# A change to a kernel

A Trainium2 kernel in Tile. Each change is traced through the code before it is run; then its result is given, and at the end why.

## The inputs

From the reference program:

~~~python
D_MODEL = 1024
BATCH = 1
SEQ = 512
DEPTH = 1
POOL_WINDOWS = (2, 4, 8, 16)
POOL_GROUPS = len(POOL_WINDOWS)
POOL_GROUP_DIM = D_MODEL // 16
POOL_WIDTH = POOL_GROUPS * POOL_GROUP_DIM
ATTN_PATTERNS = ((128, 1), (512, 4), (2048, 16))
N_ATTN_GROUPS = len(ATTN_PATTERNS)
HEAD_DIM = 64
HEADS_PER_GROUP = 4
N_ATTN_HEADS = N_ATTN_GROUPS * HEADS_PER_GROUP
ATTN_WIDTH = N_ATTN_HEADS * HEAD_DIM
ATTN_OUT_WIDTH = HEADS_PER_GROUP * HEAD_DIM
ROPE_THETA = 10000.0
BLOCK = 128
N_BRANCHES = 2
IN_WIDTH = POOL_WIDTH + 3 * ATTN_WIDTH + N_BRANCHES * D_MODEL
D_FF = ((8 * D_MODEL // 3 + 255) // 256) * 256
N_MOD = 9
EPS = 1e-6
kernel_name = "hybrid_pool_dilated_attn_macaron_block"
_drawn_inputs = setup_inputs
def setup_inputs(seed: int = 0) -> dict:
    key = jax.random.key(seed)
    ks = jax.random.split(key, 20)
    f32 = jnp.float32
    def lin(k, shape, fan_in, scale=1.0):
        return jax.random.normal(k, shape, f32) * (scale * fan_in ** -0.5)
    def gain(k, shape):
        return 1.0 + 0.05 * jax.random.normal(k, shape, f32)
    x = jax.random.normal(ks[0], (BATCH, SEQ, D_MODEL), f32)
    c = jax.random.normal(ks[1], (BATCH, D_MODEL), f32)
    offset = jax.random.randint(ks[2], (BATCH, 1), 0, 1024, dtype=jnp.int32)
    positions = (jnp.arange(SEQ, dtype=jnp.int32)[None, :] + offset).astype(jnp.int32)
    return {
        "x": x,
        "c": c,
        "positions": positions,
        "w_ada": lin(ks[3], (DEPTH, D_MODEL, N_MOD * D_MODEL), D_MODEL, 0.5),
        "b_ada": 0.02 * jax.random.normal(ks[4], (DEPTH, N_MOD * D_MODEL), f32),
        "g_norm_ffn1": gain(ks[5], (DEPTH, D_MODEL)),
        "w_ffn1_in": lin(ks[6], (DEPTH, D_MODEL, 2 * D_FF), D_MODEL),
        "w_ffn1_out": lin(ks[7], (DEPTH, D_FF, D_MODEL), D_FF),
        "g_norm_mix": gain(ks[8], (DEPTH, D_MODEL)),
        "w_in": lin(ks[9], (DEPTH, D_MODEL, IN_WIDTH), D_MODEL),
        "w_pool": lin(ks[10], (DEPTH, POOL_GROUPS, POOL_GROUP_DIM, POOL_GROUP_DIM), POOL_GROUP_DIM),
        "pool_scale": 1.0 + 0.1 * jax.random.normal(ks[11], (DEPTH, POOL_WIDTH), f32),
        "w_pool_branch": lin(ks[12], (DEPTH, POOL_WIDTH, D_MODEL), POOL_WIDTH),
        "w_attn_branch": lin(ks[13], (DEPTH, ATTN_OUT_WIDTH, D_MODEL), ATTN_OUT_WIDTH),
        "w_out": lin(ks[14], (DEPTH, D_MODEL, D_MODEL), D_MODEL),
        "g_norm_ffn2": gain(ks[15], (DEPTH, D_MODEL)),
        "w_ffn2_in": lin(ks[16], (DEPTH, D_MODEL, 2 * D_FF), D_MODEL),
        "w_ffn2_out": lin(ks[17], (DEPTH, D_FF, D_MODEL), D_FF),
        "g_final": gain(ks[18], (D_MODEL,)),
    }
def setup_inputs(seed=0):
    import zlib
    import numpy as np
    out = dict(_drawn_inputs(seed))
    spreads = {}
    factors = {'b_ada': 3.467,
     'g_norm_ffn1': 6.783,
     'g_norm_mix': 6.995,
     'pool_scale': 3.797,
     'g_norm_ffn2': 7.656}
    for name, (base, spread) in spreads.items():
        noise = np.random.default_rng([zlib.crc32(name.encode()), seed]).standard_normal(out[name].shape)
        drawn = base * np.exp(spread * noise) if base else spread * noise
        out[name] = __import__('jax').numpy.asarray(drawn.astype(out[name].dtype))
    for name, factor in factors.items():
        out[name] = (out[name] * factor).astype(out[name].dtype)
    return out
~~~

## The kernel

This version passes the check below. Parts that the changes do not touch are left out, as marked.

~~~python
from contextlib import ExitStack
import numpy as np
import concourse.bass as bass
import concourse.tile as tile
from concourse import mybir
F32 = mybir.dt.float32
F32R = mybir.dt.float32r
I32 = mybir.dt.int32
AF = mybir.ActivationFunctionType
OP = mybir.AluOpType
P = 128
T = 512
HT = 256
D = 1024
KT = 8
# ... lines 16 to 39 left out
def _blocks(w, c0, c1, j):
    rows = (w[:D // 2], w[D // 2:])
# ... lines 42 to 93 left out
NH = 6
# ... lines 95 to 99 left out
def chunk_widths():
    outs = [D] * (KT // 2 * (len(PARTS) - 1)) + [(FT - PARTS[-1][0]) * P] * KT
    f1 = [2 * FIRST * P] * KT + [D] * (2 * (FT - FIRST)), outs
    mix = [D] * 24 + [4 * P] * 2 + ([D] * 4 + [4 * P] * 2) * (KT // 2 - 1) + [D] * KT
    return f1, mix, ([D] * (2 * FT), outs)
class Kernel:
# ... lines 106 to 108 left out
    def plan(self):
# ... lines 110 to 117 left out
        f1i, f1o, mx, f2i, f2o = self.chunks
        self.loads, self.order, self.last = [], [], {}
        self.shifted = set()
        def plain(recs):
            for r in recs:
                n = len(self.loads)
                self.loads.append(r)
                self.last[n] = len(self.order)
                self.order.append((r[2], n, ("raw", n), None))
        def blocks(recs):
# ... lines 128 to 132 left out
            for need, src, make in ((0, r11, None), (1, x0, (x0, r12, r11)), (2, x1, (x1, r22, x0)), (3, r21, None),
                                    (3, r12, (r12, r22, r12)), (3, r22, None), (3, x0, (x0, r21, x1))):
                for j, x in enumerate((r11, r12, r22, r21)):
                    if x == src or (make and x in make):
                        self.last[n + j] = len(self.order)
                self.order.append((D, n + need, src, make))
# ... lines 139 to 170 left out
        self.pos, self.held, self.retired, self.half = 0, None, [], None
        self.small, self.smalls = None, []
        self.at, self.start, self.top = {}, {}, 0
# ... lines 174 to 176 left out
    def fetch(self, n=None):
        n = len(self.order) - 1 if n is None else min(n, len(self.order) - 1)
        while self.fetched <= self.order[n][1]:
            i = self.fetched
            name, off, w = self.loads[i]
            free = self.small if self.small is not None and w <= T else self.free
# ... lines 183 to 202 left out
    def room(self, i, held):
        w, u, at, pieces = self.order[i][0], self.unit(i), self.top, []
# ... lines 205 to 215 left out
        low = min((self.start[j] for j in range(held, i)), default=self.top)
        return (pieces, at) if at - low <= RING else None
# ... lines 218 to 221 left out
    def split_hi(self):
        held = max(self.pos - 1, 0) if self.held is None else self.held
# ... lines 224 to 229 left out
        if got is None:
            assert i >= self.pos, "no room"
            return False
        self.start[i] = self.top
        self.at[i], self.top = got
        self.fetch(i)
        assert self.fetched > self.order[i][1], "no buffer"
# ... lines 237 to 244 left out
        for y, x in parts:
            self.nc.scalar.activation(self.hi[:, y], r[:, x], AF.Copy)
# ... lines 247 to 250 left out
    def split_lo(self):
# ... lines 252 to 254 left out
        for y, x in parts:
            self.nc.vector.tensor_tensor(self.lo[:, y], r[:, x], self.hi[:, y], op=OP.subtract)
# ... lines 257 to 259 left out
        for n in [n for n in self.buf if self.last[n] == i]:
            b = self.buf.pop(n)
            if not any(b is x for x in self.retired):
                (self.small if any(b is x for x in self.smalls) else self.free).append(b)
    def look(self, ahead=3):
        if self.held is not None:
# ... lines 266 to 268 left out
    def take(self):
        i = self.pos
        self.split(i)
        assert self.done > i
        self.pos += 1
        u, res = self.unit(i), []
        for o, c in self.at[i]:
            for x in range(o, o + c.stop - c.start, u):
                res.append((self.hi[:, x:x + u], self.lo[:, x:x + u]))
        return res
    def mm3(self, ps, hi, lo, uh, ul, start, stop):
        M = self.nc.tensor.matmul
        M(ps, hi, uh, start=start, stop=False)
        M(ps, hi, ul, start=False, stop=False)
        M(ps, lo, uh, start=False, stop=stop)
    def settle(self, bank, hi, uh):
        self.nc.tensor.matmul(bank[:, :HT - SHIFT], hi, uh[:, SHIFT:HT], start=True, stop=True, skip_group_check=True)
    def nb(self):
        b = self.banks[self.bi % len(self.banks)]
        self.bi += 1
        return b
    def ada_fetch(self, j, n=1):
        t = self.ada_free.pop(0) if self.ada_free is not None else self.adaw.tile([P, D], F32, name="ada")
        for c in np.split(np.arange(D), n):
            c = slice(c[0], c[-1] + 1)
            self.nc.sync.dma_start(t[:, c], self.a["wada"][j * P:(j + 1) * P, c])
        self.adat[j] = t
    def ada_do(self, j, n=1, between=None):
        t, mod = self.adat.pop(j), self.mod[:, j:j + 1]
        for i in range(n):
            c = slice(i * D // n, (i + 1) * D // n)
            o = self.part if i else mod
            self.nc.vector.scalar_tensor_tensor(t[:, c], t[:, c], 1.0, self.cond[:, c], op0=OP.mult, op1=OP.mult,
                                                accum_out=o)
            if i:
# ... lines 304 to 310 stand in the diff
        m = self.mod[:, j0:j1]
        nc.vector.tensor_tensor(m, m, v[:, j0:j1], op=OP.add)
        if which == "scale":
            nc.vector.scalar_tensor_tensor(m, m, 1.0, g, op0=OP.add, op1=OP.mult)
        elif which == "half":
            nc.vector.tensor_scalar(m, m, 0.5, None, op0=OP.mult)
    def bg(self):
        if self.ada_next >= self.ada_stop:
            return
        self.bg_fetch()
        self.ada_do(self.ada_next)
        self.ada_next += 1
        self.bg_fetch()
        s, k = divmod(self.ada_next, 8)
        if k == 0:
            s -= 1
            kind = ("shift", "scale", None)[s % 3]
            if s % 3 == 2:
                kind = "gate" if s == 5 else "half"
            self.ada_fin(kind, 8 * s, 8 * s + 8, self.g(s // 3))
    def bg_fetch(self):
        while self.ada_ahead < min(self.ada_stop, self.ada_next + self.ada_depth) and self.ada_free != []:
# ... lines 333 to 336 left out
    def sumsq(self, m, src):
# ... lines 338 to 343 left out
        return lambda: nc.vector.tensor_tensor(self.acc, self.acc, s, op=OP.add)
    def stats_t(self, bank, hs, parts=None, between=None):
# ... lines 346 to 352 left out
        self.nc.scalar.activation(r, bank[:, c], AF.Sqrt, bias=self.eps, scale=1.0 / D)
# ... lines 354 to 356 left out
    def spread(self, bank, hs):
# ... lines 358 to 383 left out
    def norm_b(self, n, k, hs, t):
        S = self.mod[:, 24 * n + k:24 * n + k + 1]
        self.nc.vector.scalar_tensor_tensor(self.UL[k][:, hs], t[:, hs], S, self.UH[k][:, hs],
                                            op0=OP.add, op1=OP.subtract)
# ... lines 388 to 399 left out
    def tail_step(self, m, hs, bank, gate, s):
        Hm = self.H[m][:, hs]
        self.nc.vector.scalar_tensor_tensor(Hm, bank[:, hs], gate[:, m:m + 1], Hm, op0=OP.mult, op1=OP.add)
        self.nc.scalar.activation(s, Hm, AF.Square)
    def out_tail(self, ms, ksrc, gate, nxt, squares):
        nc = self.nc
        tiles, starts, put = {}, {}, []
        A, Bh = slice(0, HT), slice(HT, T)
        step = None
        self.held = self.pos
        for h, hs in enumerate((A, Bh)):
            for m in ms:
# ... lines 412 to 423 left out
                for i, (hi, lo, uh, ul) in enumerate(ks):
                    if h == 1 and m == ms[1] and i == 3:
                        self.stats_t(self.B[6], A)
                    if h == 1 and m == ms[2] and i == 1:
                        self.spread(self.B[6], A)
                        step = self.norm_steps(nxt, A)
                        step(0)
                    self.mm3(bank[:, hs], hi, lo, uh[:, hs], ul[:, hs], i == 0, i == len(ks) - 1)
# ... lines 432 to 439 left out
                put.append(lambda s=s, hs=hs: nc.vector.tensor_tensor(self.acc[:, hs], self.acc[:, hs], s, op=OP.add))
# ... lines 441 to 444 left out
    def out_end(self, ms, ksrc, gate):
        nc = self.nc
        v, g = nc.vector, nc.gpsimd
        tiles = {}
        A, Bh = slice(0, HT), slice(HT, T)
        rA, rB = self.B[6], self.B[7]
        self.held = self.pos
# ... lines 452 to 458 left out
        for h, hs in enumerate((A, Bh)):
            for m in ms:
# ... lines 461 to 469 left out
                for i, (hi, lo, uh, ul) in enumerate(tiles[m]):
                    if h and m == ms[1] and i == n // 2:
                        self.stats_t(rA, A)
                    if h and m == ms[2] and i == n // 2:
                        self.spread(rA, A)
# ... lines 475 to 479 left out
                    self.mm3(bank[:, hs], hi, lo, uh[:, hs], ul[:, hs], i == 0, i == n - 1)
# ... lines 481 to 490 left out
                v.tensor_tensor(self.acc[:, hs], self.acc[:, hs], s, op=OP.add)
# ... lines 492 to 496 left out
        def warm(n):
            for _ in range(n):
# ... lines 499 to 502 left out
        self.spread(rB, Bh)
        rC = self.nb()
        self.spread(rC, Bh)
        nc.scalar.activation(self.R[:, Bh], rC[:, Bh], AF.Copy)
        for e, j, queue in ((v, 0, nc.sync), (v, 3, nc.scalar), (v, 4, nc.sync), (v, 5, nc.scalar), (g, 1, nc.sync),
                            (v, 6, nc.scalar), (v, 7, nc.sync), (g, 2, nc.scalar)):
            final(e, j, Bh, self.R if e is g else rB)
            store(j, j + 1, Bh, queue)
    def head(self, n, banks, table):
        nc = self.nc
        A, Bh = slice(0, HT), slice(HT, T)
        self.held = self.pos
        stepA, stepB = self.stepA, self.norm_steps(n, Bh)
        w = [self.take() for _ in banks]
        both, late = list(range(4)), (0, 1, 2)
        steps = [(k, late) for k in range(4)] + [(k, (3,)) for k in range(4)] + [(k, both) for k in range(4, KT)]
        for h, hs in enumerate((A, Bh)):
            for i, (k, which) in enumerate(steps if h == 0 else [(k, both) for k in range(KT)]):
                if h == 0:
# ... lines 522 to 525 left out
                    if i == 8:
                        self.spread(self.B[7], Bh)
# ... lines 528 to 536 left out
        self.held = None
# ... lines 538 to 562 left out
    def u_steps(self, n):
        nc, v = self.nc, self.nc.vector
        (a11, a12), (a21, a22) = self.U4
        def add(o, x, y, op):
# ... lines 567 to 572 left out
        def whole(u, k):
            x = slice(k, k + 4)
            hi, lo = (y.rearrange("p (k t) -> p k t", k=KT)[:, x, :HT] for y in (self.UHv, self.ULv))
            return lambda: v.tensor_tensor(u.rearrange("p (k t) -> p k t", k=4), hi, lo, op=OP.add)
        adds = [add(a22, a21, a22, OP.add), add(a21, a11, a21, OP.subtract), add(a11, a22, a11, OP.subtract),
                add(a12, a12, a11, OP.subtract)]
        return ([whole(a11, 0), whole(a12, 4)] if n else []) + adds, [split(2, a21), split(1, a11), split(0, a22), split(3, a12)]
# ... lines 580 to 587 left out
    def product(self, bank, u, start, extra=0):
# ... lines 589 to 592 left out
        for p in range(2):
            o = bank[:, p * HT:(p + 1) * HT]
            for k in range(4):
                (hi, lo), (uh, ul) = w[4 * p + k], u[k]
                M(o, hi, uh, start=start and p == 0 and k == 0, stop=False, skip_group_check=True)
                M(o, hi, ul, start=False, stop=False, skip_group_check=True)
                M(o, lo, uh, start=False, stop=k == 3, skip_group_check=True)
    def duo(self, j, first, last, extra):
# ... lines 601 to 619 left out
        def high():
            copy(self.HHall[:, j % NH * T:(j % NH + 2) * T], c)
        def low():
            x = slice(j % NH * T, (j % NH + 2) * T)
            v.tensor_tensor(self.HLall[:, x], c, self.HHall[:, x], op=OP.subtract)
        for i, (bank, u, start) in enumerate(((A, blk(lo4, T1), True), (B, S[0], True), (A, S[1], False),
                                              (C, blk(hi4, T1), False), (A, S[2], False), (B, S[3], False),
                                              (A, blk(hi4, T2), False))):
            if i == 6:
                v.tensor_tensor(q(c)[:, :, 1, :], r(u3), r(p5), op=OP.add)
# ... lines 630 to 645 left out
            elif i == 6:
                silu(1, A)
                v.tensor_tensor(q(c)[:, :, 0, :], r(B), r(u2), op=OP.add)
        if last:
            mult()
            high()
            low()
        else:
            self.later(1, mult)
            self.later(2, high)
            self.later(2, low)
    def ffn2(self):
        self.put, self.now = [], 0
        bk = [self.nb() for _ in range(4)]
        self.head(2, bk, AF.Silu)
        adds, (s2, s1, s0, last) = self.u_steps(2)
        self.todo = adds[:3] + [s0[0], adds[3], s0[1], s2[0], adds[4], s2[1], s1[0], adds[5], s1[1]]
        do = lambda n: [self.todo.pop(0)() for _ in range(n)]
# ... lines 664 to 671 left out
        self.ffn(2, 4, lambda: [f() for f in last])
# ... lines 673 to 675 left out
    def open_ffn(self):
# ... lines 677 to 680 left out
        self.Xall = xp.tile([P, 4 * D], F32, name="X")
        a11, a21, a12, a22 = (self.Xall[:, i * D:(i + 1) * D] for i in range(4))
# ... lines 683 to 692 left out
    def ffn(self, n, j, last=None):
        nc, v = self.nc, self.nc.vector
        gate = self.mod[:, 24 * n + 16:24 * n + 24]
        def beside():
            if n == 0:
                self.bg()
                if part == 0:
                    self.bg()
        for part, (k0, k1) in enumerate(PARTS):
            tail = part + 1 == len(PARTS)
            extra = 1
            while j < pairs_before(n, part):
# ... lines 705 to 707 left out
                else:
                    self.duo(j, last, tail and j + 2 == FT, extra)
                    last, extra = None, 0
                    j += 2
            if n == 0:
                last = self.beside_out(part) or last
            nk = k1 - k0
            hk = [(self.HH[k % NH], self.HL[k % NH]) for k in range(k0, k1)]
            if not tail:
                for m in range(0, KT, 2):
# ... lines 718 to 720 left out
                    for ka, kb in ((0, nk - 1), (nk - 1, nk)) if m == 0 else ():
                        for i in range(2):
                            for k in range(ka, kb):
                                self.mm3(bs[i], *w[nk * i + k], *hk[k], k == 0, k == nk - 1)
                    for i, b in enumerate(bs):
                        for k in range(nk if m else 0):
                            self.mm3(b, *w[nk * i + k], *hk[k], k == 0, k == nk - 1)
                        v.scalar_tensor_tensor(self.H[m + i], b, gate[:, m + i:m + i + 1], self.H[m + i],
                                               op0=OP.mult, op1=OP.add)
                        if n == 0 and part:
                            self.later((6, 13)[i], self.bg) if m + 2 == KT else self.bg()
# ... lines 732 to 735 left out
            def ks(m):
                w = self.take()
                self.split_hi()
                return [(hi, lo, *hk[k]) for k, (hi, lo) in enumerate(w)]
            self.look()
            if n == 2:
                self.sums.close()
# ... lines 743 to 751 left out
            for m in range(3 if n else 4):
# ... lines 753 to 756 left out
                v.scalar_tensor_tensor(self.H[m], bs[m], gate[:, m:m + 1], self.H[m], op0=OP.mult, op1=OP.add)
                add = self.sumsq(m, self.H[m])
# ... lines 759 to 761 left out
                add()
# ... lines 763 to 769 left out
    def beside_out(self, part):
        if part == 0:
            assert not self.adat
            self.ada_pool.close()
            self.ada_free, self.ada_stop = [self.cs, self.AR], 48
            self.bg_fetch()
            self.sums = self.open_sums()
            self.todo, last = self.splits[:3], self.splits[3]
            self.ready = False
            self.todo.append(self.more)
            return last
        if part == len(PARTS) - 1:
            assert self.ada_next == 48 and not self.adat, self.ada_next
            self.ada_free = None
            self.retired = self.rawx
            self.free = [b for b in self.free if not any(b is x for x in self.rawx)]
            assert not self.todo
            self.trig_spread()
        if part == 2:
            self.todo = self.trig()
    def mix_sums(self, x, slots):
        nc, v = self.nc, self.nc.vector
        b, H, L = self.cs, {}, {}
        def whole(o, k, h):
            hi, lo = (y.rearrange("p (k t) -> p k t", k=KT)[:, k:k + 4, h * HT:(h + 1) * HT] for y in (self.UHv, self.ULv))
            v.tensor_tensor(o.rearrange("p (k t) -> p k t", k=4), hi, lo, op=OP.add)
        def hi(i):
            H[i] = slots[i][0]()
            nc.scalar.activation(H[i], x[i], AF.Copy)
        def lo(i):
            L[i] = slots[i][1]()
# ... lines 801 to 815 stand in the diff
        ang, n, r, cs = (self.tr[:, i * P:i * P + w] for i, w in ((0, P), (1, P), (2, P), (3, 2 * P)))
        for q in range(4):
            nc.sync.dma_start(self.pi[32 * q:32 * q + 32], bass.AP(tensor=pos.tensor, offset=pos.offset + q * P,
                                                                   ap=[[0, 32], [1, P]]))
        magic = 1.5 * 2.0 ** 23
        lim = float(np.nextafter(np.float32(np.pi), np.float32(0)))
        todo = [lambda: v.tensor_copy(ang, self.pi),
                lambda: v.tensor_scalar(ang, ang, self.invf, None, op0=OP.mult),
                lambda: v.tensor_scalar(n, ang, 1.0 / TWO_PI, None, op0=OP.mult),
                lambda: v.tensor_scalar(n, n, magic, None, op0=OP.add),
                lambda: v.tensor_scalar(n, n, -magic, None, op0=OP.add)]
        src = ang
        for c in _cw_parts():
            todo.append(lambda c=c, src=src: v.scalar_tensor_tensor(r, n, -c, src, op0=OP.mult, op1=OP.add))
            src = r
        todo.append(lambda: v.tensor_scalar(r, r, lim, -lim, op0=OP.min, op1=OP.max))
        def sines():
            nc.scalar.activation(cs[:, :P], r, AF.Abs)
            nc.scalar.activation(cs[:, :P], cs[:, :P], AF.Sin, bias=self.hpi, scale=-1.0)
            nc.scalar.activation(cs[:, P:], r, AF.Sin)
        def store():
            for q in range(4):
                nc.sync.dma_start(self.scr2.rearrange("f (s q t) -> f s q t", s=2, q=4)[:, :, q, :],
                                  cs[32 * q:32 * q + 32].rearrange("f (s t) -> f s t", s=2))
        return todo + [sines, lambda: None, store]
    def trig_spread(self):
        for b in range(4):
            self.nc.sync.dma_start(self.cs[32 * b:32 * b + 32], self.scr2)
# ... lines 844 to 851 left out
        by = lambda x: x.rearrange("p (i c) -> p c i", c=classes)
        nc.vector.tensor_tensor(dst[:, hp * T:hp * T + T].rearrange("p (c i) -> p c i", c=classes), by(bank), by(self.cos),
                                op=OP.mult)
    def rope_b(self, dst, hp, classes, w):
# ... lines 856 to 858 left out
        v.tensor_tensor(d, d, w.rearrange("p (i c) -> p c i", c=classes), op=OP.add)
    def mm_tile(self, hooks=()):
        hooks = dict(hooks)
        self.look()
        w = self.take()
        b = self.nb()
        for k in range(KT):
            for f in hooks.get(k, ()):
                f()
            self.mm3(b, *w[k], self.UH[k], self.UL[k], k == 0, k == KT - 1)
        return b
# ... lines 870 to 872 left out
    def at_scores(self, u):
# ... lines 874 to 876 left out
        for i, g in enumerate(gs):
            for h in range(2):
                rows = slice(64 * h, 64 * h + 64)
                q, k = (x[g][rows, hp * T:hp * T + T] for x in (self.qt, self.kt))
# ... lines 881 to 884 left out
                S = self.bS[h][:, 2 * P * hp:2 * P * hp + 2 * P]
                nc.tensor.matmul(S[:, o], q[:, toks], k[:, ks], start=True, stop=True, skip_group_check=True)
    def at_exp(self, u):
# ... lines 888 to 897 left out
        for h in range(2):
            cs = slice(h * 256 + c0, h * 256 + 256)
            S = self.bS[h][:, 2 * P * hp + c0:2 * P * hp + 2 * P]
            nc.vector.tensor_tensor_reduce(p[:, cs], S, mask[:, c0:], 1.0, 3.0 * NEG, op0=OP.add, op1=OP.max,
                                           accum_out=mx[:, h:h + 1])
        nc.vector.tensor_scalar(nb, mx, -0.125, None, op0=OP.mult)
        for h in range(2):
            cs = slice(h * 256 + c0, h * 256 + 256)
            nc.scalar.activation(p[:, cs], p[:, cs], AF.Exp, bias=nb[:, h:h + 1], scale=0.125,
# ... lines 907 to 924 left out
    def at_values(self, u):
# ... lines 926 to 928 left out
        for j in range(first, 2):
            for h in range(2):
                hc = 64 * (2 * hp + h)
                x = self.v23[:, n, 256 * j + hc:256 * j + hc + 64] if kind else self.v1[:, n - 1 + j, hc:hc + 64]
# ... lines 933 to 938 left out
    def at_swap(self):
# ... lines 940 to 942 left out
    def at_merge(self):
# ... lines 944 to 955 left out
        v.tensor_tensor(d1, d1, d2, op=OP.add)
# ... lines 957 to 959 left out
    def at_fT(self, bank):
        nc, v = self.nc, self.nc.vector
        for n in range(4):
            nc.tensor.matmul(bank[:8, n * P:n * P + P], self.f[:, n, :], self.ident, start=True, stop=True,
                             skip_group_check=True)
        nc.scalar.activation(self.fT[:8], bank[:8], AF.Copy)
        v.tensor_tensor(self.fT[32:40], bank[:8], self.fT[:8], op=OP.subtract)
    def at_spread(self, banks):
        for i, b in enumerate(banks):
            hp, w = i // 2, i % 2
            self.nc.tensor.matmul(b, self.sel[:, (4 * w + 2 * hp) * 64:(4 * w + 2 * hp + 2) * 64], self.fT, start=True,
                                  stop=True)
    def at_y(self, banks):
        nc, v = self.nc, self.nc.vector
        for hp in range(2):
# ... lines 975 to 977 left out
            v.tensor_tensor(x, x, y, op=OP.add)
            nc.scalar.activation(self.YH[hp], x, AF.Copy)
            v.tensor_tensor(self.YL[hp], x, self.YH[hp], op=OP.subtract)
    def pool_diff(self, t, bank):
        nc, g = self.nc, self.nc.gpsimd
        w0 = POOL_W[2 * t]
        p, a, b = (self.scratch(i) for i in range(3))
        if t:
            p = self.v23.rearrange("p c f -> p (c f)")[:, 2 * T:2 * T + 528]
        d = self.kt[0][:, T * t:T * t + T]
        g.memset(p[:, :16], 0.0)
        nc.scalar.activation(p[:, 16:], bank, AF.Copy)
        src, w, bufs = p, 1, [a, b]
        have = {}
        while w < 2 * w0:
            rows = slice(0, P) if 2 * w <= w0 else slice(64, P)
            o = bufs[0] if src is not bufs[0] else bufs[1]
            g.tensor_tensor(o[rows, 2 * w - 1:], src[rows, 2 * w - 1:], src[rows, w - 1:528 - w], op=OP.add)
            src, w = o, 2 * w
            have[w] = o
        for half, w in ((0, w0), (1, 2 * w0)):
            rows = slice(64 * half, 64 * half + 64)
            s = have[w]
            ic = self.icnt[rows, 16 * t:16 * t + 16]
            g.tensor_scalar(d[rows, 16:], s[rows, 32:], 1.0 / w, None, op0=OP.mult)
# ... lines 1003 to 1010 stand in the diff
                rows = slice(64 * r, 64 * r + 64)
                nc.tensor.matmul(banks[r][64 * t:64 * t + 64], self.wpool[rows, t * P + 64 * r:t * P + 64 * r + 64],
                                 self.pd[t][rows], start=True, stop=True, skip_group_check=True)
        for r, b in enumerate(banks):
            sc = self.vecs[:, 104 + r:105 + r]
            nc.scalar.activation(self.PH[r], b, AF.Copy, scale=sc)
            nc.vector.scalar_tensor_tensor(self.PL[r], b, sc, self.PH[r], op0=OP.mult, op1=OP.subtract)
    def mix(self):
        nc, tc = self.nc, self.tc
        v, M = nc.vector, nc.tensor.matmul
        self.prob, self.probT, self.pd = {}, {}, {}
        self.ready = False
# ... lines 1023 to 1030 stand in the diff
            self.qt = [ma.tile([P, 2 * T], F32, name=f"q{g}") for g in range(3)]
            self.kt = [ma.tile([P, 2 * T], F32, name=f"k{g}") for g in range(3)]
            self.v1 = ma.tile([P, D], F32, name="v1").rearrange("p (n f) -> p n f", n=4)
            self.v23 = ma.tile([P, 4, T], F32, name="v23")
            self.o1 = ma.tile([P, 2, T], F32, name="o1")
            self.o23 = self.qt[0].rearrange("p (a t) -> p a t", a=2)
            self.st, self.stn, self.f = (self.stp.tile([P, 4, 8], F32, name=x) for x in ("st", "stn", "f"))
            self.fT, self.sel = (self.stp.tile([64, T], F32R, name=x) for x in ("fT", "sel"))
            self.m1, self.l1 = (self.stp.tile([P, 16], F32, name=x) for x in ("m1", "l1"))
            masks = ma.tile([P, 3 * P], F32, name="masks")
            nc.sync.dma_start(masks, self.a["cst"][:, 163:547])
            self.mask = [masks[:, :256], masks[:, 128:]]
            self.wpool = ma.tile([P, 2 * P], F32, name="wpool")
# ... lines 1044 to 1050 stand in the diff
            for i in range(4):
                self.rope_a(bk[i], *to[i], 1, self.v23[:, i, :], sw[i])
            free = [b for b in self.B if b not in bk]
            self.banks, self.bi = free[:3], 0
            self.bS, self.bT, self.bO = bk[:2], bk[2:], free[3]
            self.look(1)
            self.held = self.pos
            w = self.take() + self.take()
            self.look(2)
            for n in range(4):
                if n:
                    self.split(self.pos + n - 1)
                    self.fetch()
                b = self.nb()
                ts = slice(n * P, n * P + P)
                for k in range(KT):
                    hi, lo = w[k]
                    M(b[:, :256], self.UH[k][:, ts], hi, start=k == 0, stop=False)
                    M(b[:, :256], self.UH[k][:, ts], lo, start=False, stop=False)
                    M(b[:, :256], self.UL[k][:, ts], hi, start=False, stop=k == KT - 1)
# ... lines 1071 to 1080 stand in the diff
                sc, old = pipe
                todo = [(self.at_values, old), (self.at_turn, sc), (lambda f: f(), between), (self.at_scores, new),
                        (self.at_exp, new)]
                h = {5: [lambda f=f, u=u: f(u) for f, us in todo for u in us]}
                for k, f in extra:
                    h.setdefault(k, []).append(f)
                pipe[0], pipe[1] = list(new), sc
                return h
            todo = [x for n in range(4) for x in ([(0, n, hp) for hp in range(2)], [])]
            rest = []
            for g in (1, 2):
                for dst in (self.qt[g], self.kt[g]):
                    for hp in range(2):
                        b = self.mm_tile(hooks(todo.pop(0), rest + [(7, self.bg)]))
                        rt = [self.scratch(2 * i + hp)[:, :T] for i in range(2)]
                        self.rope_a(b, dst, hp, 4, *rt)
                        rest = [(6, lambda dst=dst, hp=hp, w=rt[1]: self.rope_b(dst, hp, 4, w))]
            g23 = [[(1, c, hp) for hp in range(2)] for c in range(4)]
            uc = {}
            def by_class(c):
                uc[c] = (ma if c % 2 else mp).tile([P, D], F32R, name="v1" if c % 2 else "uc")
                nc.scalar.activation(uc[c].rearrange("p (k i) -> p k i", k=KT),
# ... lines 1103 to 1128 stand in the diff
                        f()
                    (hi, lo), uh = w[k], uc[c][:, k * P:k * P + P]
                    M(b, uh, hi, start=k == 0, stop=False)
                    M(b, uh, lo, start=False, stop=False)
                    M(b, self.UL[k][:, c::4], hi, start=False, stop=k == KT - 1)
                    if k == 4:
                        self.split(self.pos + c)
# ... lines 1136 to 1151 stand in the diff
        self.merge_out(gates, last, ma)
        outer.close()
    def gate_duo(self, s, c, p5, last, rest):
        nc, v = self.nc, self.nc.vector
        copy = lambda o, x: nc.scalar.activation(o, x, AF.Copy)
        T1, T2 = slice(0, HT), slice(HT, T)
        blk = lambda ks, t: [(self.UH[k][:, t], self.UL[k][:, t]) for k in ks]
        lo4, hi4 = range(4), range(4, 8)
        S = lambda i: [tuple(x[:, k * HT:(k + 1) * HT] for x in self.S[i]) for k in range(4)] if i < 3 else blk(lo4, T2)
        A, B, C = self.nb(), self.nb(), self.nb()
        q = lambda x, h: x.rearrange("p (j h t) -> p j h t", j=2, h=2)[:, :, h, :]
        r = lambda x: x.rearrange("p (j t) -> p j t", j=2)
        sig = lambda o, x: nc.scalar.activation(o, x, AF.Sigmoid)
        for i, (bank, u, start) in enumerate(((A, lambda: blk(lo4, T1), True), (B, lambda: S(0), True),
                                              (A, lambda: S(1), False), (C, lambda: blk(hi4, T1), False),
                                              (A, lambda: S(2), False), (B, lambda: S(3), False),
                                              (A, lambda: blk(hi4, T2), False))):
            if i == 6:
                v.tensor_tensor(q(c, 1), q(c, 1), r(p5), op=OP.add)
# ... lines 1171 to 1174 left out
            if i == 0:
                copy(C, A)
                if last:
                    last()
# ... lines 1179 to 1187 left out
            elif i == 6:
                sig(q(s, 1), r(A))
                v.tensor_tensor(q(c, 0), r(B), q(c, 0), op=OP.add)
        sig(c, c)
    def merge_out(self, ready, last, ma):
        nc, tc = self.nc, self.tc
        v = nc.vector
        with tc.tile_pool(name="mg", bufs=1) as mg:
            sc = [mg.tile([P, 2 * T], F32, name=x) for x in ("gs", "gc")]
            p5, raw = mg.tile([P, T], F32, name="p5"), mg.tile([P, D], F32, name="raw")
# ... lines 1198 to 1200 left out
            self.X, self.retired = [self.AR, self.cs], []
# ... lines 1202 to 1207 left out
            def branch(m):
# ... lines 1209 to 1214 left out
                for b, xh, xl, o in ((pb, self.PH, self.PL, 0), (ab, self.YH, self.YL, 2)):
                    for k in range(2):
                        self.mm3(b, *w[o + k], xh[k], xl[k], k == 0, k == 1)
                def merge():
                    v.tensor_tensor(gp, gp, pb, op=OP.mult)
                    v.tensor_tensor(ga, ga, ab, op=OP.mult)
                    v.tensor_tensor(gp, gp, ga, op=OP.add)
# ... lines 1222 to 1229 left out
            do = lambda n=1: [rest.pop(0)() for _ in range(n)]
            place(tile_of(ma, "q1"), 6)
            place(tile_of(ma, "k1"), 7)
            for j in MERGED[::2]:
                if j < 6:
                    if j == 4:
                        self.retired = [raw]
                        self.free = [b for b in self.free if b is not raw]
                    self.gate_duo(*sc, p5, last, do)
                    last = None
                for m in (j, j + 1):
                    if m < 4:
                        place(tile_of(*((ma, "q0"), (ma, "o1"), (mg, "m3"), (ma, "q2"))[m]), m)
                    elif m == 4:
                        place(tile_of(ma, "v23", 4), 4, 5)
                    branch(m)
            self.ready = False
            self.ada_free, self.ada_stop, self.ada_depth = [ma.tile([P, D], F32, name=x) for x in ("k0", "k2", "v1")], 72, 2
# ... lines 1248 to 1250 left out
                self.look()
                w = self.take()
                return [(*w[k], MH[k], ML[k]) for k in MERGED]
            kl = [ks(0)]
            do(2)
            kl.append(ks(1))
            do()
            bs = [self.nb(), self.nb()]
            for ka, kb in ((0, KT - 1), (KT - 1, KT)):
                for m in range(2):
                    for k in range(ka, kb):
                        self.mm3(bs[m], *kl[m][k], k == 0, k == KT - 1)
            for m in range(5):
                if m > 1:
                    bs.append(self.nb())
                    for k, x in enumerate(ks(m)):
# ... lines 1267 to 1274 stand in the diff
            self.banks, self.bi = self.B[:6], 0
            self.out_tail((5, 6, 7), ks, gate, 2, lambda m: sc[m % 2][:, m // 6 * T:(m // 6 + 1) * T])
    def build(self):
        nc, tc, ctx, a = self.nc, self.tc, self.ctx, self.a
        ctx.enter_context(tc.manual_schedule())
        per = ctx.enter_context(tc.tile_pool(name="per", bufs=1))
        self.tp = ctx.enter_context(tc.tile_pool(name="tp", bufs=3))
        psum = ctx.enter_context(tc.tile_pool(name="psum", bufs=1, space=bass.MemoryType.PSUM))
        self.plan()
        tl = lambda n, w, dt=F32: per.tile([P, w], dt, name=n)
        self.free = [tl(f"raw{i}", CW) for i in range(3)]
        self.hi, self.lo = tl("whi", RING, F32R), tl("wlo", RING, F32R)
        self.vecs = tl("vecs", 106)
        self.Hall = tl("H", KT * T)
        self.H = [self.Hall[:, k * T:(k + 1) * T] for k in range(KT)]
        tl("pad0", 16)
# ... lines 1291 to 1294 left out
        self.UH, self.UL = ([x[:, k * T:(k + 1) * T] for k in range(KT)] for x in (self.UHv, self.ULv))
        self.AR = tl("AR", 2 * T)
        self.acc, self.R = self.AR[:, :T], self.AR[:, T:]
        self.mod, self.part = tl("mod", 72), tl("part", 1)
        self.hpi, self.r4 = tl("hpi", 1), tl("r4", 4)
        self.cond = tl("cond", D)
        self.ones = tl("ones", P)
        self.invf, self.sign, self.icnt, self.ident = cst[:, 0:1], cst[:, 1:2], cst[:, 3:35], cst[:, 35:163]
        self.cst = cst
        self.cs = tl("cs", 2 * T)
        self.cos, self.sin = self.cs[:, :T], self.cs[:, T:]
        tl("pad", 32)
        self.tr, self.pi = tl("tr", 5 * P), tl("pi", P, I32)
        self.B = [psum.tile([P, T], F32, name=f"bank{i}") for i in range(8)]
        self.banks, self.bi = self.B[:6], 0
        self.adat = {}
        self.todo = []
# ... lines 1312 to 1318 stand in the diff
            self.put, self.now = [], 0
            self.startup()
            self.ffn(0, FIRST)
            self.sums.close()
        self.mix()
        with self.open_ffn() as self.f2:
            self.sums, self.retired = self.open_sums(), []
            self.ffn2()
    def startup(self):
        nc, a = self.nc, self.a
        v, M = nc.vector, nc.tensor.matmul
        def warm(n, x):
            for _ in range(n):
                M(self.B[5][:, :P], self.ones, x[:, :P], start=True, stop=True)
        nc.scalar.preload_act_table(AF.Silu)
        v.memset(self.ones, 1.0)
# ... lines 1335 to 1340 left out
        for k in range(0, KT, 2):
            two = slice(k * T, (k + 2) * T)
            nc.sync.dma_start(self.Hall[:, two], a["xT"][:, two])
# ... lines 1344 to 1357 left out
        def part(s, first, last):
            for n in range(4):
                M(self.B[7][:, n * P:(n + 1) * P], s[:, n * P:(n + 1) * P], self.ones, start=first and n == 0, stop=last,
                  skip_group_check=True)
        acc = [self.acc, self.R]
        for k in range(KT):
# ... lines 1364 to 1367 left out
            elif k > 1:
                a2 = acc[2 if k == 7 else k % 2]
                v.tensor_tensor(a2, a2, s, op=OP.add)
# ... lines 1371 to 1374 left out
        nc.scalar.activation(self.r4, self.B[7][:, ::P], AF.Sqrt, bias=self.eps, scale=1.0 / D)
# ... lines 1376 to 1382 left out
        v.scalar_tensor_tensor(b1, b1, 1.0, g, op0=OP.add, op1=OP.mult)
        self.ada_fin("shift", 0, 1)
        def scale(k):
            m = self.mod[:, 8 + k:9 + k]
            v.scalar_tensor_tensor(m, m, g[:, k:k + 1], b1[:, k:k + 1], op0=OP.mult, op1=OP.add)
# ... lines 1388 to 1400 left out
        for k in range(KT):
# ... lines 1402 to 1417 left out
            for (hi, lo), b in zip(w, banks):
                M(b, hi, self.UH[k], start=k == 0, stop=False)
            for (hi, lo), b in zip(w, banks):
                M(b, hi, self.UL[k], start=False, stop=False)
            for (hi, lo), b in zip(w, banks):
                M(b, lo, self.UH[k], start=False, stop=k == KT - 1)
        self.ada_next = self.ada_ahead = 16
        self.ada_stop = 24
# ... lines 1426 to 1473 left out
def kernel(**inputs):
# ... lines 1475 to 1480 left out
    out = nc.dram_tensor("out_0_dram", (D, T), F32, kind="ExternalOutput").ap()
# ... lines 1482 to 1485 left out
~~~

## The check

Each version is built for the chip and then run in the instruction-level simulator with its race detector on. The run must end, and the outputs must be finite and agree with the reference within bounds. A version can fail by a data race, a semaphore race, a deadlock, NaN or inf, wrong values, a read of memory that it has not written, or a refusal by the build. The simulator fills memory that was never written with NaN and refuses most reads of bytes that still belong to an earlier tile. Tile gives a tile its slot at its first write; tiles of one tag take their slots in the order in which the code first writes them, while other ready work may be reordered; a deadlock over slots is found when the kernel is built.

## Change 1, to the kernel above

~~~diff
--- before.py
+++ after.py
@@ -304,7 +304,7 @@
                 self.nc.vector.tensor_tensor(mod, mod, o, op=OP.add)
             elif between:
                 between()
-        if self.ada_free is not None and not any(t is x for x in self.ada_gone):
+        if self.ada_free is not None:
             self.ada_free.append(t)
     def ada_fin(self, which, j0, j1, g=None):
         nc, v = self.nc, self.vecs
@@ -801,15 +801,15 @@
             v.tensor_tensor(L[i], x[i], H[i], op=OP.subtract)
         sub = lambda o, y, z: v.tensor_tensor(o, y, z, op=OP.subtract)
         def last():
-            u = x[0].rearrange("p (k t) -> p k t", k=4)
+            u = x[3].rearrange("p (k t) -> p k t", k=4)
             nc.scalar.activation(self.S[3][0], u, AF.Copy)
             sub(self.S[3][1], u, self.S[3][0])
             self.S[:3] = [[H[i], L[i]] for i in range(3)]
         self.S = [None] * 3 + [[y.rearrange("p (k t) -> p k t", k=KT)[:, :4, HT:] for y in (self.UHv, self.ULv)]]
-        return [lambda: whole(b, 0, 1), lambda: whole(x[0], 4, 1),
-                lambda: (v.tensor_tensor(x[0], x[0], b, op=OP.add), hi(0)), lambda: whole(x[1], 0, 0),
-                lambda: sub(x[2], x[1], b), lambda: (sub(x[1], x[0], x[1]), lo(0)),
-                lambda: (hi(2), whole(x[0], 4, 0)), lambda: (hi(1), sub(x[0], x[0], x[1])), lambda: lo(2), lambda: lo(1)], last
+        return [lambda: whole(b, 0, 1), lambda: whole(x[0], 4, 1), lambda: v.tensor_tensor(x[0], x[0], b, op=OP.add),
+                lambda: whole(x[1], 0, 0), lambda: sub(x[2], x[1], b), lambda: sub(x[1], x[0], x[1]),
+                lambda: (hi(0), whole(x[3], 4, 0)), lambda: lo(0), lambda: sub(x[3], x[3], x[1]), lambda: hi(1),
+                lambda: hi(2), lambda: lo(2), lambda: lo(1)], last
     def trig(self):
         nc, v = self.nc, self.nc.vector
         pos = self.a["pos"]
@@ -1003,8 +1003,9 @@
             g.tensor_tensor(d[rows, :16], s[rows, 16:32], ic, op=OP.mult)
             g.tensor_tensor(d[rows], d[rows], p[rows, 16:], op=OP.subtract)
         self.pd[t] = d
-    def pool_map(self):
+    def pool_map(self, high, low):
         nc = self.nc
+        self.PH, self.PL = high, low
         banks = (self.bO, self.bS[0])
         for t in range(2):
             for r in range(2):
@@ -1023,8 +1024,9 @@
         self.ti = 0
         outer = ExitStack()
         mp = outer.enter_context(tc.tile_pool(name="mx", bufs=1))
-        two = lambda pool, n, dt=F32R: [pool.tile([P, T], dt, name=f"{n}{i}") for i in range(2)]
-        self.PH, self.PL, self.YH, self.YL = (two(mp, n) for n in ("PH", "PL", "YH", "YL"))
+        x = [mp.tile([P, D], F32, name=n) for n in ("PH", "PL", "YH")]
+        two = lambda n: [t[:, i * T:(i + 1) * T] for t in [mp.tile([P, D], F32R, name=n)] for i in range(2)]
+        wide = lambda pool, n: lambda: pool.tile([P, D], F32R, name=n)
         ma = outer.enter_context(tc.tile_pool(name="ma", bufs=1))
         with tc.tile_pool(name="rt", bufs=1) as self.rt, tc.tile_pool(name="aw", bufs=2) as self.aw, \
                 tc.tile_pool(name="stp", bufs=1) as self.stp:
@@ -1044,7 +1046,8 @@
             nc.sync.dma_start(self.wpool, self.a["wpool"])
             bk = [self.nb() for _ in range(4)]
             self.head(1, bk, AF.Exp)
-            self.ada_free, self.ada_stop, self.ada_depth = [self.AR], 64, 2
+            uf = mp.tile([P, D], F32, name="uc")
+            self.ada_free, self.ada_stop, self.ada_depth = [self.AR, uf], 61, 2
             self.bg_fetch()
             to = [(self.qt[0], 0), (self.qt[0], 1), (self.kt[0], 0), (self.kt[0], 1)]
             sw = [self.qt[2][:, :T], self.qt[2][:, T:], self.kt[2][:, :T], self.kt[2][:, T:]]
@@ -1071,10 +1074,12 @@
                 nc.scalar.activation(self.v1[:, n, :], b[:, :256], AF.Copy)
                 for i in ((), (0, 1), (2,), (3,))[n]:
                     self.rope_b(*to[i], 1, sw[i])
+                if n == 1:
+                    self.ada_free += [self.v23.rearrange("p n f -> p (n f)")[:, i * D:(i + 1) * D] for i in range(2)]
+                if n:
+                    self.bg()
                 if n == 2:
-                    mine = [self.v23.rearrange("p n f -> p (n f)")[:, i * D:(i + 1) * D] for i in range(2)]
-                    self.ada_free += mine
-                    self.bg()
+                    self.ada_free = [t for t in self.ada_free if t is not uf]
             self.held = None
             pipe = [[], []]
             def hooks(new, extra=(), between=()):
@@ -1103,26 +1108,23 @@
                                      self.UHv.rearrange("p (k i c) -> p c k i", k=KT, c=4)[:, c], AF.Copy)
             b = self.mm_tile(hooks([], rest + [(3, self.bg), (6, lambda: by_class(0)), (7, self.bg)]))
             self.pool_diff(0, b)
-            self.ada_gone = mine
-            self.ada_free = [x for x in self.ada_free if not any(x is y for y in mine)] + [self.cs]
-            self.ada_depth = 1
-            b = self.mm_tile(hooks(g23[0], [(2, lambda: by_class(1)), (3, self.bg), (7, self.bg)]))
-            self.pool_diff(1, b)
-            wide = lambda pool, n: lambda: pool.tile([P, D], F32R, name=n)
+            assert self.ada_next == 61 and not self.adat, self.ada_next
             v4 = []
             def half(i):
                 if not v4:
                     v4.append(ma.tile([P, 2 * D], F32R, name="v23"))
                 return v4[0][:, i * D:(i + 1) * D]
-            sums, last = self.mix_sums([self.qt[2], self.qt[1], self.kt[1]], [[wide(ma, "k2"), wide(mp, "uc")],
+            sums, last = self.mix_sums(x + [self.qt[2]], [[wide(ma, "k2"), wide(mp, "uc")],
                                        [wide(ma, "v1"), wide(ma, "k0")], [lambda: half(0), lambda: half(1)]])
             nxt = lambda: sums.pop(0)()
+            b = self.mm_tile(hooks(g23[0], [(2, lambda: by_class(1)), (3, nxt), (7, nxt)]))
+            self.pool_diff(1, b)
             self.held = self.pos
             w = [x for _ in range(4) for x in self.take()]
             for c in range(4):
                 mid = [lambda c=c: by_class(c + 1)] if c in (1, 2) else []
-                hk = hooks(g23[c + 1], [(7, self.bg)], mid) if c < 3 else \
-                    hooks([], [(2, self.at_swap), (2, nxt), (3, nxt), (6, nxt), (7, nxt)])
+                hk = hooks(g23[c + 1], [(2, nxt), (7, nxt)] if c < 2 else (), mid) if c < 3 else \
+                    hooks([], [(2, self.at_swap), (2, nxt), (3, nxt), (6, nxt)])
                 b = self.nb()
                 for k in range(KT):
                     for f in hk.get(k, ()):
@@ -1136,16 +1138,17 @@
                         self.fetch()
                 v.tensor_copy(self.v23[:, c, :], b)
             self.held = None
-            assert self.ada_next == 64 and not self.adat, self.ada_next
-            gates = [self.mm_tile(hooks([], [(1, nxt), (3, nxt), (5, self.at_merge)]))]
+            gates = [self.mm_tile(hooks([], [(5, self.at_merge), (7, nxt)]))]
             v.memset(self.fT.bitcast(F32), 0.0)
             v.tensor_tensor(self.sel.rearrange("p (j d) -> p j d", j=8),
                             *(self.ident[:64, r:r + 8, None].to_broadcast([64, 8, 64]) for r in (0, 32)), op=OP.add)
-            gates.append(self.mm_tile({1: [nxt], 3: [nxt], 6: [self.pool_map, lambda: self.at_fT(self.bS[1])]}))
+            pool_map = lambda: self.pool_map(two("PH"), two("PL"))
+            gates.append(self.mm_tile({1: [nxt], 3: [nxt], 6: [pool_map, lambda: self.at_fT(self.bS[1])]}))
             rest = [b for b in self.banks if b not in gates] + [self.bS[0]]
             spread = [self.bS[1], self.bO] + self.bT
             self.banks, self.bi = gates + rest + spread, 2
-            gates.append(self.mm_tile({1: [nxt], 3: [nxt], 4: [lambda: self.at_spread(spread)]}))
+            gates.append(self.mm_tile({1: [nxt], 4: [lambda: self.at_spread(spread)]}))
+            self.YH, self.YL = two("YH"), two("YL")
             self.at_y(spread)
             gates.append(self.mm_tile())
             assert not sums
@@ -1267,8 +1270,7 @@
                         self.mm3(bs[m], *x, k == 0, k == KT - 1)
                 v.scalar_tensor_tensor(self.H[m], bs[m], gate[:, m:m + 1], self.H[m], op0=OP.mult, op1=OP.add)
                 self.sumsq(m, self.H[m])()
-                self.bg()
-                if m < 3:
+                for _ in range((3, 3, 2, 2, 1)[m]):
                     self.bg()
             assert self.ada_next == 72 and not self.adat, self.ada_next
             self.ada_free = None
@@ -1312,7 +1314,7 @@
         dram = ctx.enter_context(tc.tile_pool(name="dram", bufs=1, space=bass.MemoryType.DRAM))
         self.scr = dram.tile([T, 8], F32, name="scr")
         self.scr2 = dram.tile([32, 2 * T], F32, name="scr2")
-        self.ada_free, self.ada_depth, self.ada_gone = None, 3, []
+        self.ada_free, self.ada_depth = None, 3
         with self.open_ffn():
             self.ada_pool = ExitStack()
             self.adaw = self.ada_pool.enter_context(tc.tile_pool(name="f1a", bufs=4))
~~~

### Trace

1. The hunks, in order.
 - `ada_do`: the `ada_gone` test goes, so every finished buffer returns to `ada_free`.
 - `mix_sums`: a fourth buffer `x[3]`; thirteen entries instead of ten; `last` reads `x[3]`.
 - `pool_map(high, low)` sets `self.PH`, `self.PL` itself.
 - `mix`: eight [P, T] tiles become three F32 [P, D] tiles under tags `PH`, `PL`, `YH` in `mp` (list `x`), and `two(n)` later makes F32R [P, D] tiles under tags of the same names. `wide` moves up.
 - `mix`: `uf`, tag `uc`, joins `ada_free`; `ada_stop` is 61 instead of 64.
 - The `n` loop: the two halves of `v23` join at n == 1, `bg` runs at n = 1, 2, 3, and `uf` leaves at n == 2.
 - The class loop and gates: `nxt` hooks are redistributed; `pool_map` gets `two("PH"), two("PL")`; `YH`, `YL` are made before `at_y`.
 - `merge_out`: bg counts (3, 3, 2, 2, 1).
 - `build`: the `ada_gone` initialisation goes.

2. Ada counts. `ada_next` is 48 on entry by the assert in `beside_out`. With `[AR, uf]` and depth 2, the fetch puts 48 in AR and 49 in `uf` (the fetch body is left out, taken as one `ada_fetch` per trip). At n = 1, free is [va, vb]; `bg` does 48, frees AR and fetches 50 into va. At n = 2, `bg` does 49 from `uf`, fetches 51 into vb, and free is [AR, uf]; the filter leaves [AR]. At n = 3, 50 is done and 52 goes to AR, so `ada_next` is 51. Eight rope tiles, each with `(7, self.bg)`, bring it to 59. The tile before `pool_diff(0, b)` has two more, giving 61 with nothing pending, since fetches stop at 61. The new assert holds.

3. Can `uf` still be pending when `by_class(0)` takes tag `uc`? Job 49 ends at n = 2, before the filter, and `uf` is absent afterwards. `by_class(0)` comes at k = 6 of a much later tile. The slot is free by then, so this closes.

4. Does a returned half of `v23` meet live values? Jobs 59 and 60 are finished before `pool_diff(1, b)` uses `v23` at 2T and before `v.tensor_copy(self.v23[:, c, :], b)`. The assert at 61 closes it. At n = 1 the halves had served `rope_a` as scratch; `rope_b` receives only `sw[i]`. The middle of `rope_a` is left out, but its accesses precede the fetches and Tile orders them.

5. `merge_out`: 3 + 3 + 2 + 2 + 1 = 11 and 61 + 11 = 72, as the assert there wants. Job 64 completes at m = 0, so `ada_fin("scale", ...)` precedes `out_tail`'s `norm_steps(2)`. Closed.

6. Algebra of `mix_sums`. Entries by index: 0 `whole(b,0,1)`, 1 `whole(x[0],4,1)`, 2 x0 += b, 3 `whole(x[1],0,0)`, 4 x2 = x1 - b, 5 x1 = x0 - x1, 6 hi(0) and `whole(x[3],4,0)`, 7 lo(0), 8 x3 -= x1, 9 hi(1), 10 hi(2), 11 lo(2), 12 lo(1). Each result matches the old list; the old code reused `x[0]` where `x[3]` now stands, and `last` follows. Values are right.

7. Slots of the `nxt` calls. The tile before `pool_diff(1, b)` has k = 3, 7: entries 0, 1. c = 0 has k = 2, 7: entries 2, 3. c = 1: entries 4, 5. c = 2: none. c = 3 has k = 2, 3, 6: entries 6, 7, 8. Gate 1 at k = 7: entry 9. Gate 2 at k = 1, 3: entries 10, 11. Gate 3 at k = 1: entry 12. That is thirteen, so `assert not sums` holds.

8. Early overwrites. Entry 0 writes `self.cs`; the last `rope_a`, which reads `self.cos`, has been issued before. Entry 6 takes tag `k2` and writes `qt[2]` at c = 3, k = 2; the last scores of g23[3] run at c = 2, k = 5. `at_swap` is listed ahead of `nxt` at k = 2. Entry 7 takes `uc`, last read by the matmuls of c = 2. All three close.

9. Space: four [P, D] tags of 4 KiB replace eight [P, T] tiles of 2 KiB, 16 KiB both ways, and `uf` shares tag `uc`. The sum does not grow.

10. Do the second tiles of `PH`, `PL`, `YH` come after the last read of the first? The pool has `bufs=1`, so each tag has one slot.
 - `PH`, first tile x[0]: last read is `sub` in lo(0), entry 7, at c = 3. The new `PH` is first written in `pool_map`, gate 2, k = 6. In order.
 - `YH`, first tile x[2]: last read is lo(2), entry 11, at gate 2, k = 3. The new `YH` is written in `at_y` after gate 3. In order.
 - `PL`, first tile x[1]: its last read is lo(1), `v.tensor_tensor(L[i], x[i], H[i], op=OP.subtract)` with i = 1, entry 12, at gate 3, k = 1. The new `PL` is first written by `nc.vector.scalar_tensor_tensor(self.PL[r], ...)` in `pool_map` at gate 2, k = 6. That write is coded before the read.

11. Consequence for `PL`. The new tile needs the slot of x[1], whose release depends on every accessor, lo(1) included. Both instructions belong to Vector, and the `PL` write comes first in the code. The Trainium skill's PSUM page states that the VectorE queue is strict FIFO, so a subtract behind a blocked write on that queue cannot run. The write waits for a release that waits for the subtract behind it: a cycle.

12. Could lo(1) be moved ahead? The kernel enters `tc.manual_schedule()`, which suggests written order is kept, though its body is unprinted. As data, lo(1) writes tag `k0`, whose earlier tile holds `pd[t]` (`d = self.kt[0][...]`), read by `pool_map`'s matmuls. Those matmuls can run before the `PL` write, so only a scheduler free to reorder Vector would escape. Nothing printed grants that under the manual schedule.

13. Tag `YL` has no first tile and cannot block, and `k0` at gate 3 follows the `pool_map` matmuls. No further fault appears; operand kinds are legal (F32R outputs from Scalar and Vector, as before).

14. Weighing: the ada bookkeeping, algebra, hook counts and space all close. The one fault is tag `PL`, reused in `pool_map` while x[1] still has lo(1) to come. With written order kept, the expected result is a slot deadlock found at build time; stale reads are less likely, since Tile holds the slot until release.

Verdict before the run: it deadlocks (chance of passing: 6 in 100).

### Result

The version deadlocked.

~~~text
DeadlockException: Deadlock detected!
Tile PL_4618 (needed by I-4624, InstTensorScalarPtr from kernel.py::1018) is waiting for a slot of tag 'PL' (without tag= or offset=, a tile's tag is its name) of pool 'mx' (bufs=1); all of that tag's slots are held by PL_3260.
If the tiles on a line above must be live at the same time, raise bufs= for their tag or give some of them another tag.
  line 1484, in kernel: with tile.TileContext(nc) as tc, ExitStack() as ctx:
~~~

## Trying a fix

Steps 10 and 11 found this: `PL_3260` is x[1], `PL_4618` the tile that `pool_map` first writes through I-4624, line 1018, and lo(1) still follows. Exchanging the tags of x[1] and x[2] gives each second tile a first tile that is already fully read.

~~~diff
--- before.py
+++ after.py
@@ -1025,5 +1025,5 @@
         outer = ExitStack()
         mp = outer.enter_context(tc.tile_pool(name="mx", bufs=1))
-        x = [mp.tile([P, D], F32, name=n) for n in ("PH", "PL", "YH")]
+        x = [mp.tile([P, D], F32, name=n) for n in ("PH", "YH", "PL")]
         two = lambda n: [t[:, i * T:(i + 1) * T] for t in [mp.tile([P, D], F32R, name=n)] for i in range(2)]
         wide = lambda pool, n: lambda: pool.tile([P, D], F32R, name=n)
~~~

With `PL` under x[2], its last read is lo(2) at gate 2, k = 3, before `pool_map` at k = 6. With `YH` under x[1], lo(1) at gate 3, k = 1 precedes `at_y`. Tile sizes, hook counts and arithmetic stay as they are. A fault hidden behind the deadlock, such as a slot reused in a left-out line, remains the main risk, but the printed order shows none. Chance of passing: 88 in 100.

The patched version passed the check.

The run confirms that exchanging the two tags removes the deadlock and that no second fault fails the check; the patched version was not run on a chip. It is a cure: each reused slot is now released by code written earlier. Nothing of the change is given up, and the tag sharing stays. By the same order a tag of its own for x[1] would also break the cycle, at 4 KiB more per partition; no run tried it, and whether that space is free is not printed. No run tested the other hunks alone.

## Why change 1 failed

Tiles of one tag share its `bufs` slots, and a tile keeps its slot until its last access, so when no slot is spare, a deadlock follows if an access still due on the earlier tile is kept behind the later tile's first write, as lo(1) on Vector was kept behind the `PL` write. The message gives the slot count, the code the order. Before the change `PH`, `PL`, `YH` and `YL` were eight separate [P, T] tiles, and the sums used `self.qt[2]`, `self.qt[1]` and `self.kt[1]`, so the sums' buffers shared no slot with `PH`, `PL`, `YH` or `YL`.

On a chip. The build stops while the instructions are being ordered, so no program exists and nothing reaches a chip.

The trace in hindsight. Steps 10 and 11 decided it, and they hold, save that lo(0) in step 10 subtracts by `v.tensor_tensor`, not by `sub`; the order is the same.

Step 5 is false in "Job 64 completes at m = 0". The three calls at m = 0 do jobs 61, 62 and 63 and leave `ada_next` at 64, which triggers `ada_fin("scale", ...)`; job 64 follows at m = 1. The sum 61 + 11 = 72 stands.

Step 2 rested on the left-out fetch body, step 4 on the unprinted middle of `rope_a`, and step 12 on a guess about `manual_schedule()`. The result settles step 12's doubt: no reordering escaped. The patched version keeps the ada counts, hook slots and space that steps 2 to 9 weighed, and it passed.

To carry over. When a buffer is given the tag of a later tile and the tag has no spare slot, find the buffer's last access, read or write, including those deferred through a hook list, and check that it is written in the code before the later tile's first write, or that nothing keeps it behind that write.
